# A change to a kernel

A Trainium2 kernel in raw Bass. Each change is traced through the code before it is run; then its result is given, and at the end why.

## The inputs

From the reference program:

~~~python
D_MODEL = 1024
BATCH = 1
SEQ = 512
DEPTH = 2
CTX_LEN = 256
GRID_W = 64
N_EVEN = (DEPTH + 1) // 2
N_ODD = DEPTH // 2
N_MOD = 9
D_FF = 2816
NORM_EPS = 1e-6
NEG_INF = -1e30
ROPE_BASE = 10000.0
NA_HEADS = 8
NA_HD = 64
NA_WIN_H = 8
NA_WIN_W = 16
NA_QB_W = 16
NA_KB_W = NA_QB_W + NA_WIN_W
NA_PROJ = 3 * NA_HEADS * NA_HD
DN_HEADS = 4
DN_DK = 128
DN_DV = 128
DN_CONV = 5
DN_CHUNK = 64
DN_QKV = DN_HEADS * (2 * DN_DK + DN_DV)
DN_PROJ = DN_QKV + DN_HEADS * DN_DV + 4 * DN_HEADS
EVEN_PROJ = NA_PROJ + DN_PROJ
EVEN_MIX_W = NA_HEADS * NA_HD + DN_HEADS * DN_DV
SWA_HEADS = 16
SWA_KV_HEADS = 4
SWA_HD = 64
SWA_WINDOW = 128
SWA_BLOCK = 128
ODD_PROJ = (SWA_HEADS + 2 * SWA_KV_HEADS) * SWA_HD
ODD_MIX_W = SWA_HEADS * SWA_HD
kernel_name = "hybrid_na_deltanet_swa_prefix_dit"
_drawn_inputs = setup_inputs
def setup_inputs(seed: int = 0) -> dict:
    key = jax.random.key(seed)
    ks = jax.random.split(key, 20)
    f32 = jnp.float32
    def nrm(k, shape, fan_in, gain=1.0):
        return jax.random.normal(k, shape, f32) * (gain * fan_in ** -0.5)
    dt = jnp.exp(jax.random.uniform(ks[14], (N_EVEN, 2, DN_HEADS), f32, math.log(1e-3), math.log(1e-1)))
    return {
        "x": jax.random.normal(ks[0], (BATCH, SEQ, D_MODEL), f32),
        "c": jax.random.normal(ks[1], (BATCH, D_MODEL), f32),
        "ctx": jax.random.normal(ks[2], (BATCH, CTX_LEN, D_MODEL), f32),
        "c_ctx": jax.random.normal(ks[3], (D_MODEL,), f32),
        "ada_w": nrm(ks[4], (DEPTH, D_MODEL, N_MOD * D_MODEL), D_MODEL, 0.5),
        "ada_b": 0.02 * jax.random.normal(ks[5], (DEPTH, N_MOD * D_MODEL), f32),
        "norm_g": 1.0 + 0.02 * jax.random.normal(ks[6], (DEPTH, 3, D_MODEL), f32),
        "ffn_w_up": nrm(ks[7], (DEPTH, 2, D_MODEL, 2 * D_FF), D_MODEL),
        "ffn_w_down": nrm(ks[8], (DEPTH, 2, D_FF, D_MODEL), D_FF),
        "even_w_in": nrm(ks[9], (N_EVEN, D_MODEL, EVEN_PROJ), D_MODEL),
        "even_w_out": nrm(ks[10], (N_EVEN, EVEN_MIX_W, D_MODEL), EVEN_MIX_W),
        "na_rpb": 0.1 * jax.random.normal(ks[11], (N_EVEN, NA_HEADS, 2 * NA_WIN_H - 1, 2 * NA_WIN_W - 1), f32),
        "dn_conv_w": nrm(ks[12], (N_EVEN, DN_CONV, DN_QKV), DN_CONV),
        "dn_a_log": jnp.log(jax.random.uniform(ks[13], (N_EVEN, 2, DN_HEADS), f32, 1.0, 16.0)),
        "dn_dt_bias": dt + jnp.log(-jnp.expm1(-dt)),
        "dn_norm_w": 1.0 + 0.02 * jax.random.normal(ks[15], (N_EVEN, DN_DV), f32),
        "odd_w_in": nrm(ks[16], (N_ODD, D_MODEL, ODD_PROJ), D_MODEL),
        "odd_w_out": nrm(ks[17], (N_ODD, ODD_MIX_W, D_MODEL), ODD_MIX_W),
        "swa_sink": jax.random.normal(ks[18], (N_ODD, SWA_HEADS), f32),
        "final_norm_g": 1.0 + 0.02 * jax.random.normal(ks[19], (D_MODEL,), f32),
    }
def setup_inputs(seed=0):
    import zlib
    import numpy as np
    out = dict(_drawn_inputs(seed))
    spreads = {}
    factors = {'norm_g': 7.243,
     'na_rpb': 23.609,
     'dn_norm_w': 8.0,
     'swa_sink': 8.0,
     'final_norm_g': 8.127}
    for name, (base, spread) in spreads.items():
        noise = np.random.default_rng([zlib.crc32(name.encode()), seed]).standard_normal(out[name].shape)
        drawn = base * np.exp(spread * noise) if base else spread * noise
        out[name] = __import__('jax').numpy.asarray(drawn.astype(out[name].dtype))
    for name, factor in factors.items():
        out[name] = (out[name] * factor).astype(out[name].dtype)
    return out
~~~

## The kernel

This version passes the check below. Parts that the changes do not touch are left out, as marked.

~~~python
import numpy as np
import concourse.bass as bass
from concourse import mybir
from contextlib import ExitStack
D = 1024
T_LAT, T_CTX = 512, 256
T = T_LAT + T_CTX
P = 128
KD = D // P
DEPTH = 2
N_MOD = 9
D_FF = 2816
# ... lines 13 to 17 left out
HD = 64
GRID_W, ROWS = 64, T_LAT // 64
NA_PROJ = 3 * NA_HEADS * HD
DN_QKV = DN_HEADS * 3 * P
CONV = 5
RAW_SLOTS, SPLIT_SLOTS = 4, 3
ADA_BUFS = 3
ADA_FIRST = KD
ADA_LAG = 4
# ... lines 27 to 33 stand in the diff
TU = T + 2
AT = 512 - TU // 2 + 1
U_CTX, U_LAT = 1, 1 + T_CTX
def segments(layer, f):
    return [LAT] if (layer, f) == (DEPTH - 1, 1) else [LAT, CTX]
def ffn_products(layer, f):
    items = []
    j = 0
    for part, n in enumerate(PARTS):
# ... lines 43 to 82 left out
def attention_products(units):
    items = []
    for k in range(len(units) + PT_LAG):
        late = units[k - PT_LAG:k - PT_LAG + 1] if k >= PT_LAG else []
        items += [("PT", u) for u in late]
        items += [("S", u) for u in units[k:k + 1]]
        items += [("O", u) for u in late]
# ... lines 90 to 95 stand in the diff
    return u % (4 if u < 24 else 2) == (3 if u < 24 else 1)
def even_products():
    s = [("proj", 0, w, i) for w in ("dq", "dk", "dv") for i in range(4)] + [("proj", 0, "ab", 0)]
# ... lines 99 to 101 left out
    for i, x in enumerate([("proj", 0, w, i) for w in ("nq", "nk", "nv") for i in range(4)]):
        s += [x] + norms[i:i + 1] + ([("cum",)] if x == ("proj", 0, "nv", 2) else [])
    both = lambda kind, *r: [(kind, r[0], d, *r[1:]) for d in range(2)]
# ... lines 105 to 148 left out
def build(nc, a, out, items):
# ... lines 150 to 154 left out
    number = {x: i for i, x in enumerate(items)}
    plan = ada_plan(items)
    ada_order = ada_chunks(0, [0]) + [c for i in sorted(plan) for c in plan[i]]
    ada_no = {c: n for n, c in enumerate(ada_order)}
    term_no = {c[:2]: n for n, c in enumerate([c for c in ada_order[ADA_FIRST:] if c[2] == KD - 1])}
    on_dve = lambda n: 2 * n
    norm_no = {x: i for i, x in enumerate([x for x in items if x[0] == "norm"])}
    glu_no = {x[1:]: i for i, x in enumerate([x for x in items if x[0] == "up"])}
    no = {kind: {x: i for i, x in enumerate([x for x in items if x[0] == kind])} for kind in {x[0] for x in items}}
    conv_no = {x: i for i, x in enumerate([x for x in items if x[0] == "proj" and x[2] in ("dq", "dk", "dv")])}
    stage_no = {x: i for i, x in enumerate([x for x in items if x[0] == "proj" and x[2] in ("z", "nq", "nk", "nv")])}
    odd_no = {x: i for i, x in enumerate([x for x in items if x[0] == "proj" and x[1] == 1])}
    pt_act_no = {x: i + 1 for i, x in enumerate([x for x in items if x[0] == "PT" and not 16 <= x[1] < 24])}
    proj_order = [x for x in items if x[0] == "proj" and x[1] == 0]
    res_no = {x: i for i, x in enumerate([x for x in items if x[0] in RESIDUAL])}
    squares = {}
    residuals = []
    for x in items:
        if x[0] in RESIDUAL:
            residuals.append(x)
        elif x[0] == "norm" and residuals:
            for i, y in enumerate(residuals[-KD:]):
# ... lines 177 to 187 left out
    with ExitStack() as ctx:
        def sb(name, shape, dt=f32):
            return ctx.enter_context(nc.sbuf_tensor(name, shape, dt))
# ... lines 191 to 196 left out
        ada_w = [sb(f"ada_w{i}", [P, D]) for i in range(ADA_BUFS)]
        cb = sb("cb", [P, 2, D])
        ada_b = sb("ada_b", [P, DEPTH, N_MOD, KD])
        norm_g = sb("norm_g", [P, DEPTH * 3 + 1, KD])
        mod = sb("mod", [P, DEPTH, N_MOD, KD, 2])
        mean_w = sb("mean_w", [P, P])
        ones_w = sb("ones_w", [P, P])
        ident = sb("ident", [P, P])
        eps = sb("eps", [P, 1])
# ... lines 206 to 212 stand in the diff
        rstd = sb("rstd", [P, TU])
        oss = sb("oss", [P, STEPS, 4])
        sink8 = sb("sink8", [P, 16])
        rpb_s = sb("rpb_s", [P, 63])
        smx, snb, sden, srec = (sb(n, [P, 56, 2]) for n in ("smx", "snb", "sden", "srec"))
        def region(name):
            guard = ExitStack()
            return guard, lambda n, shape, dt=f32: guard.enter_context(nc.sbuf_tensor(n, shape, dt))
        guard_u, ub = region("u")
        uh = ub("uh", [P, KD, TU], f32r)
        ul = ub("ul", [P, KD, TU], f32r)
        guard, tb = region("start")
        scale_w = [tb(f"scale_w{i}", [P, D]) for i in range(KD)]
        ada_start = [tb(f"ada_start{i}", [P, D]) for i in range(ADA_FIRST)]
        guard.close()
# ... lines 228 to 236 stand in the diff
        o_acc = db("o_acc", [P, STEPS, 4 * P])
        masks = db("masks", [P, 8, P])
        couple = db("couple", [P, LEVELS - 2, HALF])
# ... lines 240 to 245 left out
        guard.close()
        guard, nb = region("neighbourhood")
        nqk = nb("nqk", [P, 2, 4, T])
# ... lines 249 to 255 stand in the diff
        guard.close()
        guard_u.close()
        guard, ob = region("windowed")
        sq_q = ob("sq_q", [P, KD, T_LAT])
        sw_k, sw_vt = ob("sw_k", [P, 2, T]), ob("sw_vt", [P, STEPS, 2 * P])
        guard_r, rb = region("rotary")
        sw_v = rb("sw_v", [P, 2, T])
        rope_c, rope_s = rb("rope_c", [P, T_LAT]), rb("rope_s", [P, T_LAT])
# ... lines 264 to 270 stand in the diff
        guard, wb = region("deltanet work")
        dE, dEM, dEQ, dA, dAT, dQS = ([wb(f"{n}{i}", [P, 4, P]) for i in range(4)] for n in ("dE", "dEM", "dEQ", "dA", "dAT", "dQS"))
        guard.close()
# ... lines 274 to 277 left out
        zt = [t[:, 0:4 * P] for t in (std, sumsq, sq[0], sq[1])]
# ... lines 279 to 285 left out
        bias = [ada_w[i][:, :].rearrange("p (a k) -> p a k", a=2) for i in range(3)]
# ... lines 287 to 295 left out
        psum = ctx.enter_context(nc.psum_tensor("psum", [P, 4096], f32))
# ... lines 297 to 309 left out
        product_done = sem("product_done")
# ... lines 311 to 323 left out
        (o_summed, o_std, o_inv, o_normed, dny_read, dny_hi, dny_lo) = (sem("dn_" + n) for n in
            "o_summed o_std o_inv o_normed y_read y_hi y_lo".split())
# ... lines 326 to 328 left out
        masks_loaded, table_made, bias_made, nv_loaded, nqk_loaded, m8_loaded, rope_loaded = (sem(n) for n in
            "masks_loaded table_made bias_made nv_loaded nqk_loaded m8_loaded rope_loaded".split())
        bias_loaded = [sem(f"bias_loaded{i}") for i in range(3)]
        rpb_loaded, rpb_scaled, rpb_stored, bias_masked, bias_zeroed = (sem(n) for n in
            "rpb_loaded rpb_scaled rpb_stored bias_masked bias_zeroed".split())
# ... lines 334 to 342 stand in the diff
        def work(x):
            return 2 * (x[1] % 2) + x[2]
        def group(x):
# ... lines 346 to 352 left out
        def released(x):
# ... lines 354 to 364 left out
                return [(r_ready, group(x) - 1), (qs_ready, group(x) - 1)]
            if kind == "S":
                return [(max_done, 2 * x[1] + 2)]
            if kind == "O":
                return [(y_lo, group_of(x[1]) + 1)]
            if kind == "PT":
                return [(pt_dve, n)] + ([(pt_act, pt_act_no[x])] if x in pt_act_no else [])
            if kind == "cum":
                return [(cum_read, 2)]
            if kind == "rows":
                return [(rows_ready, 1)]
            if kind == "dnT":
                return [(at_ready, 2 * n), (qk_ready, n)]
            return [({"norm": std_ready, "l2": l2_std,
                      "cum": cum_read, "dnA": lmat_done, "dnN": n_ready, "dnY": y_ready, "dnX": x_ready, "dnV": kd_ready,
                      "dnU": vn_ready, "dnO": o_ready, "dny": dny_read, "vt": v_read, "rope": rope_done, "abt": ab_read}[kind], n)]
# ... lines 381 to 408 left out
        tenants, before = {}, {}
# ... lines 410 to 419 left out
        def banks_of(x):
            return psum[:, 512 * place[x][0]:512 * sum(place[x])]
# ... lines 422 to 491 left out
        def width(u):
            return P * len(attention(u, 0)[2])
        def scores(x, a_):
            pair = banks_of(x)
            return pair[:, 1024 * a_:1024 * a_ + width(x[1])] if x[1] >= 24 else pair[:, 512 * a_:512 * a_ + width(x[1])]
        def prob(u, a_):
            return prob_e[u % PROBS][:, a_, 0:width(u)] if u < 24 else prob_o[u % PROBS][:, a_, 1:1 + width(u)]
        def added(u, a_):
            if u < 16:
                return bias[u % 3][:, a_, :]
            if u < 24:
                return bias[0][:, 0, 2 * P:4 * P]
            return wmask[[0, 1, 1, 2][(u - 24) // KD]]
# ... lines 505 to 511 stand in the diff
        def group_bank(x):
            u = x[1]
            return banks_of(x) if u < 24 else banks_of(x)[:, 256 * (u % 4 // 2):256 * (u % 4 // 2) + 256]
# ... lines 515 to 570 left out
        def _(sp):
# ... lines 572 to 637 left out
            for x in items:
# ... lines 639 to 710 left out
                if x[0] == "S" and 1 <= x[1] < 14:
                    sp.wait_ge(max_done, 2 * x[1])
# ... lines 713 to 725 left out
        def _(pool):
            nc.gpsimd.memset(eps[:, :], EPS).then_inc(eps_set, 1)
            nc.gpsimd.memset(rstd[:, 0:1], 1.0).then_inc(ones_set, 1)
            nc.gpsimd.memset(rstd[:, TU - 1:TU], 1.0).then_inc(ones_set, 1)
            done = [FUSED]
            def split_up_to(n_slots):
                while done[0] < min(n_slots, len(slots)):
                    n = done[0]
                    _, k, w = slots[n]
                    pool.wait_ge(lo_split, n)
                    pool.wait_ge(hi_split, n + 1)
# ... lines 737 to 745 stand in the diff
                    pool.wait_ge(rpb_loaded, 16)
                    nc.gpsimd.tensor_scalar(rpb_s[0:120, :], rpb_s[0:120, :], float(HD) ** 0.5, 1.0, ALU.mult, ALU.mult) \
                        .then_inc(rpb_scaled, 1)
                if x[0] == "dnA":
# ... lines 750 to 753 left out
                    nc.gpsimd.tensor_tensor(below_tile(x[1], d), decay_tile(x[1], d), over_heads(STRICT[d]), ALU.mult).then_inc(em_ready, 1)
# ... lines 755 to 757 left out
                elif x[0] == "dnT":
                    d, n, b = x[2], group(x), work(x)
                    pool.wait_ge(a_ready, n + 1)
                    nc.gpsimd.tensor_tensor(dX[b][:, :, :], dA[b][:, :, :], over_heads(LEVEL[d]), ALU.mult).then_inc(x1_ready, 1)
                    pool.wait_ge(at_ready, 2 * n + 1)
                    pool.wait_ge(eq_ready, n + 1)
                    nc.gpsimd.tensor_tensor(dY[b][:, :, :], dAT[b][:, :, :], over_heads(LEVEL[1 - d]), ALU.mult).then_inc(y1_ready, 1)
                elif x[0] == "proj" and x[1] == 0:
# ... lines 766 to 777 left out
                    if n == 13:
# ... lines 779 to 781 left out
                        for i in range(3):
                            nc.gpsimd.memset(bias[i][:, :, 2 * P:4 * P], 0.0).then_inc(bias_zeroed, 1)
                if x[0] == "S":
                    u = x[1]
                    if u >= 24:
                        if u == 24:
                            pool.wait_ge(sink_scaled, 1)
                            pool.wait_ge(rope_done, 10)
                            pool.wait_ge(v_read, 7)
                        if u >= 24 + PROBS:
# ... lines 792 to 801 stand in the diff
            def split_up_to(n_slots):
                while done[0] < min(n_slots, len(slots)):
                    n = done[0]
# ... lines 805 to 808 left out
                    nc.scalar.activation(wh[n % SPLIT_SLOTS][:, 0:k * w], raw[n % RAW_SLOTS][:, 0:k * w],
                                         ACT.Copy).then_inc(hi_split, 1)
                    done[0] += 1
            def square(m, i):
                k = KD * m + i
                if k >= 2:
# ... lines 815 to 823 stand in the diff
                        act.wait_ge(o_summed, j)
                    for hd in range(4):
                        ins = nc.scalar.activation(o_square[hd], o_acc[:, DNY[j], P * hd:P * hd + P], ACT.Square,
                                                   accum_out=oss[:, j, hd:hd + 1])
                    ins.then_inc(o_summed, 1)
            def o_roots(first, last):
                act.wait_ge(o_summed, last)
                nc.scalar.activation(oss[:, first:last, :], oss[:, first:last, :], ACT.Sqrt, bias=eps[:, :],
                                     scale=1.0 / P).then_inc(o_std, 1)
            def decay_factor(st, d):
# ... lines 834 to 837 left out
                nc.scalar.activation(t, t, ACT.Exp, scale=-1.0).then_inc(decay_ready, 1)
            def y_high(x):
                u = x[1]
                act.wait_ge(product_done, number[x] + 1)
                dst, src = y_target(uh if u < 24 else ah, u), y_source(group_bank(x), u)
                for k in range(dst.shape[1]):
                    ins = nc.scalar.activation(dst[:, k], src[:, k], ACT.Copy)
                ins.then_inc(y_hi, 1)
# ... lines 846 to 849 left out
            def late_high(x, q):
# ... lines 851 to 858 left out
                for v, (lo, hi) in enumerate((LAT, CTX)):
                    ins = nc.scalar.activation(high[:, q, u_cols(lo, hi)], h[:, q, lo:hi], ACT.Copy,
                                               scale=mod[:, m // 3, 3 * (m % 3) + 1, q, v:v + 1])
# ... lines 862 to 866 left out
            def finish_product(x):
# ... lines 868 to 924 left out
                elif x[2] == "v":
                    for (lo, hi), t, b in parts:
                        ins = nc.scalar.activation(sw_v[:, x[3], lo:hi], t, ACT.Identity, bias=b)
                    ins.then_inc(odd_read, 1)
                else:
                    r = rope_no(x)
                    if r >= 2:
                        act.wait_ge(rope_done, r - 1)
# ... lines 933 to 937 left out
                    nc.scalar.activation(to, t, ACT.Identity, bias=b).then_inc(odd_read, 1)
            def gates():
# ... lines 940 to 942 left out
                nc.scalar.activation(sp_e[:, :, :], sp_a[:, :, :], ACT.Exp, scale=-1.0).then_inc(gate_chain, 1)
                nc.scalar.activation(ea[:, :], rows[:, 0:8], ACT.Exp).then_inc(gate_chain, 1)
                act.wait_ge(gate_chain, 3)
                nc.scalar.activation(sp_a[:, :, :], sp_e[:, :, :], ACT.Ln, bias=1.0).then_inc(gate_chain, 1)
# ... lines 947 to 966 left out
            for x in items:
                i = number[x]
                split_up_to(sum(number[y] <= i + 2 for y, _, _ in slots))
                if x[0] == "norm":
# ... lines 971 to 975 left out
                    if x == final:
                        nc.scalar.activation(std[:, 0:T_LAT // P], banks_of(x).rearrange("p (t c) -> p t c", c=512)[:, :, 0], ACT.Sqrt,
                                             bias=eps[:, :]).then_inc(std_ready, 1)
                        continue
                    nc.scalar.activation(std[:, 0:last], banks_of(x)[:, 0:last], ACT.Sqrt,
                                         bias=eps[:, :]).then_inc(std_ready, 1)
# ... lines 982 to 990 left out
                elif x[0] == "l2":
# ... lines 992 to 995 left out
                    nc.scalar.activation(l2_root, banks_of(x)[:, 0:T], ACT.Sqrt, bias=eps[:, :]).then_inc(l2_std, 1)
                elif x[0] == "cum":
                    act.wait_ge(product_done, i + 1)
                    nc.scalar.activation(eg[:, :, :], banks_of(x)[:, 0:48].rearrange("p (t c) -> p t c", c=8), ACT.Exp)
                    nc.scalar.activation(egl[:, :, :], banks_of(x)[:, 48:96].rearrange("p (t c) -> p t c", c=8),
                                         ACT.Exp).then_inc(cum_read, 1)
                    act.wait_ge(cum_scaled, 2)
                    nc.scalar.activation(kdec[:, :, :], kdec[:, :, :], ACT.Exp).then_inc(cum_scaled, 1)
                elif x[0] == "dnA" and x[1] == 0:
                    decay_factor(0, x[2])
                elif x[0] == "dnT":
                    act.wait_ge(product_done, i + 1)
                    nc.scalar.activation(dAT[work(x)][:, :, :], pair4(banks_of(x), 0), ACT.Copy).then_inc(at_ready, 1)
# ... lines 1009 to 1012 left out
                elif x[0] == "dnY":
                    d, k, b = x[2], x[3], work(x)
                    act.wait_ge(product_done, i + 1)
                    if k < LEVELS - 1:
                        nc.scalar.activation(dY[b][:, :, :], pair4(banks_of(x), 0), ACT.Copy).then_inc(y_ready, 1)
                    else:
                        nc.scalar.activation(dY[b][even_part[d], :, odd_part[d]], quarter(x)[even_part[d]], ACT.Copy).then_inc(y_ready, 1)
                elif x[0] == "dnK":
                    d, tile, b = x[2], SCAN[x[2]][x[1]], work(x)
                    act.wait_ge(product_done, i + 1)
                    for hd in range(4):
                        ins = nc.scalar.activation(dQS[b][:, hd, :], pair4(banks_of(x), 1)[:, hd, :], ACT.Copy,
                                                   scale=eg[:, tile, 4 * d + hd:4 * d + hd + 1])
                    ins.then_inc(qs_ready, 1)
                elif x[0] == "dnU":
                    act.wait_ge(product_done, i + 1)
                    nc.scalar.activation(dVn[work(x)][:, :, :], pair4(banks_of(x), 0), ACT.Copy).then_inc(vn_ready, 1)
                elif x[0] == "vt":
                    act.wait_ge(product_done, i + 1)
                    if x[1] == 0:
# ... lines 1033 to 1035 left out
                        w = 512 * (tiles.stop - tiles.start)
                        nc.scalar.activation(v_tile[:, tiles, :].rearrange("p c f -> p (c f)"), banks_of(x)[:, 0:w], ACT.Copy).then_inc(v_read, 1)
                    else:
                        nc.scalar.activation(sw_vt[:, 3 * x[2]:3 * x[2] + 3, :].rearrange("p c f -> p (c f)"),
# ... lines 1040 to 1056 stand in the diff
                        act.wait_ge(product_done, i + 1)
                        if u == 0:
                            act.wait_ge(dny_lo, 2)
# ... lines 1060 to 1068 stand in the diff
                    act.wait_ge(convolved, 12)
                    if j >= 2:
                        act.wait_ge(product_done, number[l2_items[j - 2]] + 1)
                    nc.scalar.activation(l2_sq[j % 2], dqkv[:, j // 4, j % 4, :], ACT.Square).then_inc(l2_squared, 1)
# ... lines 1073 to 1086 left out
                if x in dny_split_at:
# ... lines 1088 to 1090 left out
                    nc.scalar.activation(uh[:, 4:8, u_tile(DNY[j])], y_tile(DNY[j]), ACT.Copy).then_inc(dny_hi, 1)
# ... lines 1092 to 1100 left out
        def _(dve):
            def add_square(m, i):
                k = KD * m + i
                dve.wait_ge(squared, k + 1)
                if i == 0:
                    w = segs_of(norm_items[m])[-1][1]
                    nc.vector.tensor_copy(sumsq[:, 0:w], sq[0][:, 0:w]).then_inc(sq_summed, 1)
                else:
                    dve.wait_ge(sq_summed, k)
                    w = segs_of(norm_items[m])[-1][1]
                    nc.vector.tensor_tensor(sumsq[:, 0:w], sumsq[:, 0:w], sq[i % 2][:, 0:w], ALU.add).then_inc(sq_summed, 1)
# ... lines 1112 to 1131 left out
            def scale_product(x):
# ... lines 1133 to 1135 left out
                if x[0] == "proj" and late_proj[x[1]].index(x) >= 2:
# ... lines 1137 to 1143 left out
                    else:
                        dve.wait_ge(odd_read, odd_no[y] + 1)
                rows_ = slice(0, 16 if x[2] == "ab" else P)
                t, bank = out_tile(x)[rows_], banks_of(x)[rows_]
                if lat_only(x):
                    nc.vector.tensor_tensor(t[:, 0:T_LAT + 2], bank[:, U_LAT - 1:TU], rstd[rows_, U_LAT - 1:TU], ALU.mult).then_inc(scaled, 1)
                else:
                    nc.vector.tensor_tensor(t[:, :], bank[:, AT:AT + TU], rstd[rows_, :], ALU.mult).then_inc(scaled, 1)
# ... lines 1152 to 1186 left out
            def gates():
# ... lines 1188 to 1191 left out
                nc.vector.scalar_tensor_tensor(out=decay[:, :, :], in0=decay[:, :, :], scalar=-1.0,
                                               in1=ea[:, :].unsqueeze(1).to_broadcast([P, STEPS, 8]),
                                               op0=ALU.mult, op1=ALU.mult).then_inc(gates_ready, 1)
            def start_gains(k):
                dve.wait_ge(start_product_done, k + 1)
                nc.vector.tensor_scalar(mod[:, 0, 1, k, :], start_bank(k), scale_one[:, k:k + 1], norm_g[:, 0, k:k + 1],
                                        ALU.add, ALU.mult).then_inc(start_gain, 1)
# ... lines 1199 to 1211 left out
            def o_norms(first, last):
                for j in range(first, last):
                    oa = o_acc[:, DNY[j], :].rearrange("p (h e) -> p h e", e=P)
                    nc.vector.tensor_tensor(oa, oa, oss[:, j, :].unsqueeze(2).to_broadcast([P, 4, P]), ALU.mult).then_inc(o_normed, 1)
            def y_low(j):
                dve.wait_ge(dny_hi, j + 1)
                nc.vector.tensor_tensor(ul[:, 4:8, u_tile(DNY[j])], y_tile(DNY[j]), uh[:, 4:8, u_tile(DNY[j])].bitcast(f32),
                                        ALU.subtract).then_inc(dny_lo, 1)
# ... lines 1220 to 1278 left out
            def ada_chunk(c, between=None):
# ... lines 1280 to 1287 left out
                for v in range(2):
# ... lines 1289 to 1292 left out
                    nc.vector.scalar_tensor_tensor(out=product[:, :], in0=w[:, :], scalar=1.0, in1=cb[:, v, :],
                                                   op0=ALU.mult, op1=ALU.mult,
                                                   accum_out=mod[:, layer, t, j, v:v + 1]).then_inc(ada_summed, 1)
            def inverse(u):
                dve.wait_ge(exp_done, 2 * u + 2)
                nc.vector.reciprocal(srec[:, u, :], sden[:, u, :]).then_inc(inv_done, 1)
            def ada_term(layer, t):
# ... lines 1300 to 1305 left out
                if t % 3 == 1:
                    nc.vector.scalar_tensor_tensor(out=dst, in0=dst, scalar=1.0, in1=spread_out(norm_g[:, 3 * layer + t // 3, :]),
                                                   op0=ALU.add, op1=ALU.mult).then_inc(mod_ready, 1)
                else:
                    nc.vector.tensor_scalar(dst, dst, 1.0 if t in (0, 3, 5, 6) else 0.5, None, ALU.mult).then_inc(mod_ready, 1)
# ... lines 1311 to 1329 left out
            for x in items:
# ... lines 1331 to 1345 left out
                elif x[0] == "spread":
                    dve.wait_ge(product_done, i + 1)
                    dve.wait_ge(lo_split, len(slots))
                    for k in range(KD):
                        nc.vector.scalar_tensor_tensor(out=y_out[k], in0=h[:, k, 0:T_LAT], scalar=norm_g[:, 3 * DEPTH, k:k + 1],
                                                       in1=banks_of(x)[:, 0:T_LAT], op0=ALU.mult, op1=ALU.mult).then_inc(out_ready, 1)
# ... lines 1352 to 1363 left out
                elif x[0] == "l2":
# ... lines 1365 to 1371 left out
                    nc.vector.scalar_tensor_tensor(out=qk, in0=l2_inverse, scalar=float(P) ** -0.5 if j < 4 else 1.0, in1=qk,
                                                   op0=ALU.mult, op1=ALU.mult).then_inc(l2_done, 1)
                elif x[0] == "cum":
# ... lines 1375 to 1379 left out
                    nc.vector.scalar_tensor_tensor(out=nbe[:, :, :], in0=beta[:, :, :], scalar=-1.0, in1=eg[:, :, :],
                                                   op0=ALU.mult, op1=ALU.mult).then_inc(cum_read, 1)
# ... lines 1382 to 1390 left out
                elif x[0] == "dnT":
# ... lines 1392 to 1394 left out
                    nc.vector.tensor_tensor(dQK[b][:, :, :], pair4(banks_of(x), 1), query_tile(x[1], d), ALU.mult).then_inc(qk_ready, 1)
                elif x[0] == "dnN":
# ... lines 1397 to 1399 left out
                    if k == 1:
                        nc.vector.tensor_tensor(rotated(dN[b][:, :, :], 2), pair4(banks_of(x), 0).rearrange("p h (g l) -> p h g l", l=8),
                                                over_heads(LEVEL[d] + 1).rearrange("p h (g l) -> p h g l", l=8), ALU.mult).then_inc(n_ready, 1)
                    elif k < LEVELS - 1:
                        if k == 2 and x[1] == 0:
                            dve.wait_ge(rotate_loaded, 32)
                        nc.vector.tensor_tensor(dNI[d][o].rearrange("p h (b x r) -> p h b x r", b=2, x=2)[:, :, :, d],
                                                quarter(x)[o].rearrange("p h (r b) -> p h b r", b=2),
                                                couple[o, k - 2, :].rearrange("p (b r) -> p b r", b=2).unsqueeze(1)
                                                .to_broadcast([HALF, 4, 2, HALF // 2]), ALU.mult).then_inc(n_ready, 1)
                    else:
                        nc.vector.tensor_scalar(dN[b][o, :, e], quarter(x)[o], -1.0, None, ALU.mult).then_inc(n_ready, 1)
# ... lines 1412 to 1415 left out
                elif x[0] == "dnV":
                    d, tile, b = x[2], SCAN[x[2]][x[1]], work(x)
                    dve.wait_ge(product_done, i + 1)
                    nc.vector.tensor_tensor(dVb[b][:, :, :], pair4(banks_of(x), 0), per_head(beta, tile, d), ALU.mult).then_inc(vb_ready, 1)
                    if x[1] < LAST:
                        dve.wait_ge(cum_scaled, 3)
                        nc.vector.tensor_tensor(dKd[b][:, :, :], pair4(banks_of(x), 1), per_head(kdec, tile, d),
                                                ALU.mult).then_inc(kd_ready, 1)
# ... lines 1424 to 1435 left out
                elif x[0] == "dny":
# ... lines 1437 to 1439 left out
                    nc.vector.scalar_tensor_tensor(out=y_tile(t), in0=pair4(banks_of(x), 0), scalar=dn_w[:, :],
                                                   in1=zt[j % len(zt)].rearrange("p (k q) -> p k q", q=P),
                                                   op0=ALU.mult, op1=ALU.mult).then_inc(dny_read, 1)
                elif x[0] == "rope":
# ... lines 1444 to 1449 left out
                    nc.vector.tensor_tensor(dst, banks_of(x)[:, 0:T_LAT], rope_s[:, :], ALU.mult).then_inc(rope_mul, 1)
                    nc.vector.tensor_tensor(xr, xr, rope_c[:, :], ALU.mult).then_inc(rope_mul, 1)
                    dve.wait_ge(rope_mul, 2 * r + 2)
# ... lines 1453 to 1460 stand in the diff
                    if u < 16:
                        dve.wait_ge(bias_loaded[u % 3], 16 * (u // 3 + 1))
                    if u == 24:
                        dve.wait_ge(wmask_loaded, 48)
                        nc.vector.tensor_scalar(sink8[:, :], rows[:, 24:40], float(HD) ** 0.5, None, ALU.mult).then_inc(sink_scaled, 1)
                        dve.wait_ge(sink_scaled, 1)
                    for a_ in range(2):
                        col = 2 * tile_of(u) + a_
                        nc.vector.tensor_tensor_reduce(out=prob(u, a_), in0=scores(x, a_), in1=added(u, a_), scale=1.0,
                                                       scalar=-3.0e38 if u < 24 else sink8[:, col:col + 1], op0=ALU.add, op1=ALU.max,
# ... lines 1471 to 1487 stand in the diff
                    high, low = (uh, ul) if u < 24 else (ah, al)
                    dst, src, hi = y_target(low, u), y_source(group_bank(x), u), y_target(high, u)
                    for k in range(dst.shape[1]):
                        ins = nc.vector.tensor_tensor(dst[:, k], src[:, k], hi[:, k].bitcast(f32), ALU.subtract)
                    ins.then_inc(y_lo, 1)
# ... lines 1493 to 1528 left out
        def _(pe):
# ... lines 1530 to 1558 left out
            for x in items:
# ... lines 1560 to 1612 left out
                elif x in slot_of:
# ... lines 1614 to 1622 left out
                    if x[0] == "out" and x[2] == 0:
                        pe.wait_ge(y_lo, 6 if x[1] == 0 else 22)
                        pe.wait_ge(dny_lo, STEPS)
# ... lines 1626 to 1667 left out
                elif x[0] == "dnN":
# ... lines 1669 to 1672 left out
                    else:
                        pe.wait_ge(x_ready, no["dnX"][("dnX", x[1], d, k - 1)] + 1)
# ... lines 1675 to 1683 left out
                elif x[0] == "dnY":
                    d, k, n, b = x[2], x[3], group(x), work(x)
                    pe.wait_ge(n_ready, no["dnN"][("dnN",) + x[1:]] + 1)
# ... lines 1687 to 1698 left out
                elif x[0] == "dnX":
                    b = work(x)
                    pe.wait_ge(y_ready, no["dnY"][("dnY",) + x[1:]] + 1)
# ... lines 1702 to 1718 left out
                elif x[0] == "dnU":
# ... lines 1720 to 1723 left out
                    pe.wait_ge(y_ready, no["dnY"][("dnY", x[1], d, LEVELS - 1)] + 1)
# ... lines 1725 to 1744 left out
                elif x[0] == "vt":
# ... lines 1746 to 1752 left out
                    else:
                        pe.wait_ge(odd_read, odd_no[("proj", 1, "v", 1)] + 1)
# ... lines 1755 to 1760 left out
                elif x[0] == "rope":
                    r = x[1]
                    pe.wait_ge(odd_read, odd_no[rope_items[r]] + 1)
# ... lines 1764 to 1766 left out
                elif x[0] == "S":
# ... lines 1768 to 1770 left out
                    if u == 24:
                        pe.wait_ge(rope_done, 10)
                    heads = [attention(u, a_) for a_ in range(2)]
                    for part in range(len(heads[0][1])):
                        for a_ in range(2):
                            col, n, k = heads[a_][1][part]
                            ins = nc.tensor.matmul(scores(x, a_)[:, col:col + n], heads[a_][0], k, start=True, stop=True)
                    ins.then_inc(product_done, 1)
                elif x[0] == "PT":
                    u, n = x[1], width(x[1]) // P
                    for a_, normed_by in ((0, p0_normed), (1, p1_normed)):
                        pe.wait_ge(normed_by, u + 1)
# ... lines 1783 to 1788 stand in the diff
                    for signal in released(("PT", u)):
                        pe.wait_ge(*signal)
                    pe.wait_ge(v_read, 7 if u >= 24 else 5)
                    values = [attention(u, a_)[2] for a_ in range(2)]
                    n = len(values[0])
                    for c in range(n):
                        for a_ in range(2):
                            ins = nc.tensor.matmul(out_bank(x)[HD * a_:HD * a_ + HD, :], values[a_][c], probT(u)[:, n * a_ + c, :],
# ... lines 1797 to 1885 left out
    items = schedule()
# ... lines 1887 to 1894 left out
~~~

## The check

Each version is built for the chip and then run in the instruction-level simulator with its race detector on. The run must end, and the outputs must be finite and agree with the reference within bounds. A version can fail by a data race, a semaphore race, a deadlock, NaN or inf, wrong values, a read of memory that it has not written, or a refusal by the build. The simulator fills memory that was never written with NaN and refuses most reads of bytes that still belong to an earlier tile.

## Change 1, to the kernel above

~~~diff
--- before.py
+++ after.py
@@ -27,7 +27,7 @@
 RAW_LEAD = 2
 FUSED = 3
 NEG = -1e30
-PT_LAG = 2
+PT_LAG = 3
 PROBS = PT_LAG + 1
 V_TILES = 9
 LATE_NORMS = (0, 1, 2, 3, 4, 5)
@@ -90,6 +90,10 @@
     return items
 def group_of(u):
     return u // 4 if u < 24 else 6 + (u - 24) // 2
+def first_unit(u):
+    return 0 if u < 24 else 24
+def last_unit(u):
+    return 23 if u < 24 else 55
 def first_of_group(u):
     return u % (4 if u < 24 else 2) == 0
 def last_of_group(u):
@@ -206,7 +210,8 @@
         rows = sb("rows", [P, 40])
         conv_w = sb("conv_w", [P, 12, CONV])
         dn_w = sb("dn_w", [P, 1])
-        sq = [sb(f"sq{i}", [P, TU]) for i in range(2)]
+        sq_both = sb("sq", [P, 2 * TU])
+        sq = [sq_both[:, TU * i:TU * i + TU] for i in range(2)]
         c_cols, scale_one = sb("c_cols", [P, KD, 2]), sb("scale_one", [P, KD])
         sumsq = sb("sumsq", [P, T])
         std = sb("std", [P, T])
@@ -228,9 +233,12 @@
         guard, fb = region("ffn")
         ah = fb("ah", [P, KD, TU], f32r)
         al = fb("al", [P, KD, TU], f32r)
-        sg = [fb(f"sg{i}", [P, TU]) for i in range(2)]
-        af = [fb(f"af{i}", [P, TU]) for i in range(2)]
         ada_product = fb("ada_product", [P, D])
+        guard_g, gb = region("gates")
+        sg = [gb(f"sg{i}", [P, TU]) for i in range(2)]
+        af = [gb(f"af{i}", [P, TU]) for i in range(2)]
+        guard_g.close()
+        last_prob_o = fb("last_prob_o", [P, 2, 5 * P + 2])
         guard.close()
         guard, db = region("deltanet")
         dqkv = db("dqkv", [P, 3, DN_HEADS, T])
@@ -249,7 +257,8 @@
         guard_v, vb = region("neighbourhood values")
         nv = vb("nv", [P, 4, T])
         guard_v.close()
-        prob_e = [nb(f"prob_e{i}", [P, 2, 4 * P]) for i in range(PROBS)]
+        prob_e = [nb(f"prob_e{i}", [P, 2, 4 * P]) for i in range(PROBS - 1)]
+        prob_e += [sq_both[:, 0:2 * 4 * P].rearrange("p (a k) -> p a k", a=2)]
         nb("o_acc_unread", [P, 4, 4 * P])
         probT_e = nb("probT_e", [P, 8, P])
         v_tile = nb("v_tile", [P, V_TILES, 4 * P])
@@ -264,7 +273,7 @@
         rope_x = [rb(f"rope_x{i}", [P, T_LAT]) for i in range(2)]
         rope_p = rb("rope_p", [P, P])
         guard_r.close()
-        prob_o = [ob(f"prob_o{i}", [P, 2, 5 * P + 2]) for i in range(PROBS)]
+        prob_o = [ob(f"prob_o{i}", [P, 2, 5 * P + 2]) for i in range(PROBS - 1)] + [last_prob_o]
         probT_o = ob("probT_o", [P, 10, P])
         guard.close()
         start_product = ada_w[2]
@@ -334,9 +343,9 @@
         raw_bias_loaded = [sem(f"raw_bias_loaded{i}") for i in range(2)]
         bias_stored = [sem(f"bias_stored{i}") for i in range(2)]
         sink_scaled, sink_set, wmask_loaded = sem("sink_scaled"), sem("sink_set"), sem("wmask_loaded")
-        (max_done, neg_max, exp_done, p0_normed, p1_normed, pt_act, pt_dve, inv_done, y_hi, y_lo, v_read, odd_read, rope_mul,
+        (max_done, neg_max, exp_done, p0_normed, p1_normed, pt_first, pt_act, pt_dve, inv_done, y_hi, y_lo, v_read, odd_read, rope_mul,
          rope_done) = (sem("at_" + n) for n in
-            "max_done neg_max exp_done p0_normed p1_normed pt_act pt_dve inv_done y_hi y_lo v_read odd_read rope_mul rope_done".split())
+            "max_done neg_max exp_done p0_normed p1_normed pt_first pt_act pt_dve inv_done y_hi y_lo v_read odd_read rope_mul rope_done".split())
         abs_done = sem("dn_abs_done")
         spilled_by = [sem(f"spilled_by{i}") for i in range(2)]
         out_ready, out_stored = sem("out_ready"), sem("out_stored")
@@ -505,7 +514,7 @@
         def probT(u):
             return (probT_e if u < 24 else probT_o)[:, 0:2 * width(u) // P, :]
         def dve_tiles(u):
-            return 8 if width(u) == 5 * P else 4
+            return 4
         def out_bank(x):
             u = x[1]
             return banks_of(x)[:, P * (u % 4):P * (u % 4) + P]
@@ -737,9 +746,10 @@
                     nc.gpsimd.tensor_tensor(wl[n % SPLIT_SLOTS][:, 0:k * w], raw[n % RAW_SLOTS][:, 0:k * w],
                                             wh[n % SPLIT_SLOTS][:, 0:k * w].bitcast(f32), ALU.subtract).then_inc(lo_split, 1)
                     done[0] += 1
-            def norm_second(u):
+            def norm_heads(u):
                 pool.wait_ge(inv_done, u + 1)
-                nc.gpsimd.tensor_scalar(prob(u, 1), prob(u, 1), srec[:, u, 1:2], 1.0, ALU.mult, ALU.mult).then_inc(p1_normed, 1)
+                for a_, normed in ((0, p0_normed), (1, p1_normed)):
+                    nc.gpsimd.tensor_scalar(prob(u, a_), prob(u, a_), srec[:, u, a_:a_ + 1], 1.0, ALU.mult, ALU.mult).then_inc(normed, 1)
             for x in items:
                 split_up_to(sum(number[y] <= number[x] + 2 for y, _, _ in slots))
                 if x == ("norm", 0):
@@ -792,10 +802,10 @@
                             pool.wait_ge(exp_done, 2 * (u - PROBS) + 2)
                         t = tile_of(u)
                         nc.gpsimd.tensor_copy(prob_o[u % PROBS][:, :, 0:1], sink8[:, 2 * t:2 * t + 2].unsqueeze(2)).then_inc(sink_set, 1)
-                    if u not in (0, 24):
-                        norm_second(u - 1)
-                elif x[0] == "PT" and x[1] in (22, 54):
-                    norm_second(x[1] + 1)
+                    if u != first_unit(u):
+                        norm_heads(u - 1)
+                elif x[0] == "PT" and x[1] == last_unit(x[1]) + 1 - PT_LAG:
+                    norm_heads(last_unit(x[1]))
         @block.scalar
         def _(act):
             done = [0]
@@ -815,9 +825,10 @@
                     act.wait_ge(sq_summed, k - 1)
                 w = segs_of(norm_items[m])[-1][1]
                 nc.scalar.activation(sq[i % 2][:, 0:w], h[:, i, 0:w], ACT.Square).then_inc(squared, 1)
-            def norm_first(u):
-                act.wait_ge(inv_done, u + 1)
-                nc.scalar.activation(prob(u, 0), prob(u, 0), ACT.Copy, scale=srec[:, u, 0:1]).then_inc(p0_normed, 1)
+            def exponential(u, a_):
+                p = prob(u, a_) if u < 24 else prob_o[u % PROBS][:, a_, 0:width(u) + 1]
+                nc.scalar.activation(p, p, ACT.Exp, bias=snb[:, u, a_:a_ + 1], scale=float(HD) ** -0.5,
+                                     accum_out=sden[:, u, a_:a_ + 1]).then_inc(exp_done, 1)
             def o_squares(first, last):
                 for j in range(first, last):
                     if j:
@@ -1040,17 +1051,14 @@
                                              banks_of(x)[:, 0:6 * P], ACT.Copy).then_inc(v_read, 1)
                 elif x[0] == "S":
                     u = x[1]
-                    if u not in (0, 24):
-                        norm_first(u - 1)
-                    if u not in (0, 1, 24, 25) and last_of_group(u - 2):
-                        y_high(("O", u - 2))
+                    if u - PT_LAG >= first_unit(u) and last_of_group(u - PT_LAG):
+                        y_high(("O", u - PT_LAG))
                     act.wait_ge(neg_max, u + 1)
                     if u >= 24:
                         act.wait_ge(sink_set, u - 23)
-                    for a_ in range(2):
-                        p = prob(u, a_) if u < 24 else prob_o[u % PROBS][:, a_, 0:width(u) + 1]
-                        nc.scalar.activation(p, p, ACT.Exp, bias=snb[:, u, a_:a_ + 1], scale=float(HD) ** -0.5,
-                                             accum_out=sden[:, u, a_:a_ + 1]).then_inc(exp_done, 1)
+                    exponential(u, 0)
+                    if u + 1 < first_unit(u) + PT_LAG:
+                        exponential(u, 1)
                 elif x[0] == "PT":
                     u = x[1]
                     if x in pt_act_no:
@@ -1060,9 +1068,9 @@
                         lo, hi = dve_tiles(u), 2 * width(u) // P
                         nc.scalar.activation(probT(u)[:, lo:hi, :], banks_of(x)[:, lo * P:hi * P].rearrange("p (c q) -> p c q", q=P),
                                              ACT.Copy).then_inc(pt_act, 1)
-                    if u in (22, 54):
-                        norm_first(u + 1)
-                elif x in (("O", 23), ("O", 55)):
+                    if u + PT_LAG - 1 <= last_unit(u):
+                        exponential(u + PT_LAG - 1, 1)
+                elif x[0] == "O" and last_of_group(x[1]) and x[1] + PT_LAG > last_unit(x[1]):
                     y_high(x)
                 if x[0] in ("proj", "l2") and l2_after(x) is not None:
                     j = l2_after(x)
@@ -1453,8 +1461,6 @@
                     nc.vector.tensor_tensor(dst, dst, xr, ALU.add).then_inc(rope_done, 1)
                 elif x[0] == "S":
                     u = x[1]
-                    if u not in (0, 24):
-                        inverse(u - 1)
                     dve.wait_ge(product_done, i + 1)
                     if u == 0:
                         dve.wait_ge(bias_zeroed, 3)
@@ -1471,17 +1477,22 @@
                                                        accum_out=smx[:, u, a_:a_ + 1]).then_inc(max_done, 1)
                     dve.wait_ge(max_done, 2 * u + 2)
                     nc.vector.tensor_scalar(snb[:, u, :], smx[:, u, :], -float(HD) ** -0.5, None, ALU.mult).then_inc(neg_max, 1)
+                    if u != first_unit(u):
+                        inverse(u - 1)
                 elif x[0] == "PT":
                     u = x[1]
                     if u == 0:
                         y_low(dny_low_at[x])
                         dve.wait_ge(dny_lo, 2)
-                    dve.wait_ge(product_done, i + 1)
+                    if x in pt_act_no:
+                        dve.wait_ge(pt_first, pt_act_no[x])
+                    else:
+                        dve.wait_ge(product_done, i + 1)
                     n = dve_tiles(u)
                     nc.vector.tensor_copy(probT(u)[:, 0:n, :], banks_of(x)[:, 0:n * P].rearrange("p (c q) -> p c q", q=P)) \
                         .then_inc(pt_dve, 1)
-                    if u in (22, 54):
-                        inverse(u + 1)
+                    if u == last_unit(u) + 1 - PT_LAG:
+                        inverse(last_unit(u))
                 elif x[0] == "O" and last_of_group(x[1]):
                     u = x[1]
                     dve.wait_ge(y_hi, group_of(u) + 1)
@@ -1783,6 +1794,8 @@
                         for c in range(n):
                             ins = nc.tensor.transpose(pair[:, P * (n * a_ + c):P * (n * a_ + c + 1)],
                                                       prob(u, a_)[:, P * c:P * c + P], ident[:, :])
+                            if x in pt_act_no and n * a_ + c + 1 == dve_tiles(u):
+                                ins.then_inc(pt_first, 1)
                     ins.then_inc(product_done, 1)
                 elif x[0] == "O":
                     u = x[1]
~~~

### Trace

1. Hunks in order.
- `PT_LAG` 2→3, so `PROBS` 3→4; changes the item order and every `u % PROBS` slot.
- New helpers `first_unit` (0/24), `last_unit` (23/55).
- `sq` becomes two views of `sq_both` [P, 2·770].
- ffn region: `sg`, `af` move to a sub-region after `ada_product`; `last_prob_o` [P,2,642] is allocated over their bytes.
- `prob_e`: three tensors plus `sq_both[:, 0:1024]`.
- `prob_o`: three tensors plus `last_prob_o`.
- New semaphore `pt_first`.
- `dve_tiles` is 4 always (was 8 for width 640).
- Pool: `norm_heads` scales both heads, increments `p0_normed`, `p1_normed`.
- Pool: call sites of `norm_heads` (S u, and PT 21 / 53).
- Act: `norm_first` removed, `exponential(u, a_)` added.
- Act S: `y_high` lag, head 0 Exp, head 1 Exp only for the first two units.
- Act PT: head 1 Exp of u+2; tail `y_high`.
- DVE S: `inverse(u-1)` moves from the start to the end.
- DVE PT: waits `pt_first`; tail `inverse` at 21 / 53.
- PE PT: the fourth transpose increments `pt_first`.

2. Item order with lag 3: S0, S1, S2, PT0, S3, O0, PT1, S4, O1, …, PT20, S23, O20, PT21, O21, PT22, O22, PT23, O23. Step k holds PT(k-3), S(k), O(k-3).

3. `exp_done` order on Act. S0: e(0,0), e(0,1) since 1<3. S1: e(1,0), e(1,1) since 2<3. S2: e(2,0) only. PT0: e(2,1). S3: e(3,0). PT1: e(3,1). Last: PT21 gives e(23,1) as 21+2 ≤ 23; PT22 gives none. The count 2u+2 still marks both heads of u, so `dve.wait_ge(exp_done, 2 * u + 2)` keeps its meaning. e(u,1) follows `act.wait_ge(neg_max, u + 1)` in S u on the same queue, so `snb` is written.

4. Deadlock? Act e(2,1) sits behind `act.wait_ge(product_done, i + 1)` of PT0. PE PT0 needs `p0_normed`, `p1_normed` ≥ 1, from Pool `norm_heads(0)` at S1, which needs `inv_done` ≥ 1, from DVE at the end of S1, needing `exp_done` ≥ 2 from Act S0. All earlier. Middle trip: PT10 needs `norm_heads(10)` at S11, `inverse(10)` at DVE end of S11, e(10,1) at Act PT8, which precedes S11. Act S11 waits `neg_max` ≥ 12, which DVE increments before `inverse(10)`. Tail: DVE PT21 `inverse(23)` waits `exp_done` ≥ 48, from Act PT21, which waits only for PE PT21. Pool PT21 then runs `norm_heads(23)`. No cycle forms here.

5. `y_high` order. In S u: u-3 ∈ {3,7,11,15,19} at u = 6…22. Tail: O x with x+3 > 23 and last of group: 23 only; six increments, groups 0–5. Odd: u-3 odd in 25…51 at S28…S54 (14 calls), tail O53 and O55 (53+3 > 55): 16 calls, total 22, matching `pe.wait_ge(y_lo, … 22)`. At Act S6, `y_high(O3)` waits for PE O3, which follows PE S6 and waits `pt_dve` ≥ 4, `pt_act`; DVE PT3 precedes DVE S6. Act's wait resolves; DVE's O3 wait on `y_hi` follows it.

6. The `pt_first` increment. The loop runs `for c in range(n)` inside `a_`, and fires when `n * a_ + c + 1 == 4`. For width 640, n = 5: a_=0, c=3. For width 512, n = 4: a_=0, c=3. None is the last transpose, so no instruction carries both `pt_first` and `product_done`. For u in 16..23, `added` is 256 wide, n = 2, the fourth transpose is the last, but those units are excluded by `x in pt_act_no`. One increment per unit in `pt_act_no`, whose numbers start at 1: `dve.wait_ge(pt_first, pt_act_no[x])` is met by its own unit. The Trainium skill, "TensorE: Matmul & The Clock Gate", states matmuls end in program order, so tiles 0–3 are written at that increment.

7. PSUM banks under `pt_first`. DVE reads `banks_of(x)[:, 0:512]`: four fp32 tiles of 128 columns, 2048 bytes, exactly the first bank, as `banks_of` starts at a multiple of 512. PE goes on with tile 4 onward at column 512, the second bank. DVE against PE: different banks.

8. Act against DVE. Act reads columns `lo * P` = 512 to `hi * P`: 1024 or 1280, banks 2 and 3 of the item, after `product_done`. DVE holds only bank 1. The Trainium skill, "PSUM — Partial Sum Buffer", forbids two engines on one bank and quadrant, reads included; the split at 512 keeps them apart.

9. `probT` reuse. For the units in `pt_act_no`, DVE now writes `probT(u)[:, 0:4]` after `pt_first` only. The previous reader is PE O(u-1), issued before PT u; completion in program order of matmuls means the `pt_first` increment of PT u follows O(u-1). Act's write waits `product_done` of PT u. For u = 0 the `dny_lo` ≥ 2 waits remain.

10. `prob` slot reuse. DVE S u writes slot u%4 after `product_done` of S u. The last reader is PE PT(u-4), at step u-1, before S u on PE. Pool's `norm_heads(u-4)` precedes that PT by the `normed_by` waits. Column 0 of `prob_o`: Pool waits `exp_done` ≥ 2(u-4)+2, covering e(u-4,1). For u=28: 50, the count after unit 24's two Exps (48+2).

11. `prob_e[3]` on `sq_both[0:1024]` covers `sq[0]` and `sq[1][0:254]`; `zt` uses `sq[0][0:512]` and `sq[1][0:512]`. First write: DVE S3. Readers of `zt` are DVE "dny" ops. The `dny_lo` ≥ 2 wait at PT0 and the constant `STEPS` at "out" raise the question whether later "dny" items, and the writes of `zt`, fall among the attention items. With six tiles and `j % len(zt)` over four buffers, `zt[2]`, `zt[3]` serve j = 2, 3. If those items lie after S3 the overlap would corrupt or race. The lines placing "dny" among the S items and writing `zt` are left out. `l2_sq` and `o_square` definitions are left out too. After attention, Act `square` writes `sq` behind "out" products, which follow PT23 on PE.

12. `last_prob_o`: bytes after `ah`, `al` (2·24640) and `ada_product` (4096), at offset 53376 from the ffn start, which lies past `uh`/`ul` (49280). The windowed region starts at the u-region start: `sq_q` 16384, `sw_k` 6144, `sw_vt` 6144, three `prob_o` 15408, `probT_o` 5120: 49200 ≤ 49280, so it stays below `ah`. A fourth `prob_o` would not fit, which accounts for the placement. `last_prob_o` needs 5136 bytes inside the 12320 of `sg`/`af`. First writes: Pool column 0 at S27, DVE columns 1… at S27; each read column is written first under that name. Column 641 is never read. Earlier `sg`/`af` users are FFN items, ordered through the later projections and `rope_done` ≥ 10. Whether `out_tile` uses `sg`/`af` during projections is left out; projections finish before S24's `rope_done` and `v_read` waits.

13. Space: ffn size unchanged, `prob_e` and `prob_o` keep three tensors; no growth. PSUM placement for the new order comes from left-out lines.

14. Legality and removed waits. Pool `tensor_scalar` on SBUF `prob(u, 0)` with pointer `srec`: no PSUM operand. Removing `norm_first` drops Act's `inv_done` wait; Act's later writes go to `sden[:, u]`, one column pair per unit, never reused, and to `prob` slots gated by `neg_max`. DVE at S u no longer waits `exp_done` first; its slot write is covered by step 10, and `smx`, `snb` are per unit.

15. Weighing. No fault follows from the printed lines: counts match, no wait cycle forms, banks split at 512. The riskiest new access is DVE's early PSUM read, closed by `dve.wait_ge(pt_first, pt_act_no[x])` with the bank boundary; the open point is `prob_e[3]` over `zt`, decided in left-out lines, which would show as a race. The forecast is a pass.

Verdict before the run: it passes the check (chance of passing: 66 in 100).

### Result

The version passed the check. It also gave the right result on a Trainium2 chip.

## Why change 1 passed

A near version failed with a data race:

~~~text
PsumBankConflict: PSUM bank conflict (core 0): DVE READ(psum) and the earlier PE WRITE(psum) both use PSUM bank 4, partitions 0-31, and nothing orders them: the earlier instruction is PE instruction #6316 and engine DVE is only synchronized with PE instructions through #6314.
Prior Instruction I-17543 :  PE Matmult out=[dt.float32@psum_set+2432:[[4096, 128], [1, 128]]] in=[dt.float32@ident_set:[[128, 128], [1, 128]], dt.float32@prob_e0_set+640:[[1024, 128], [1, 128]]] start_tensor_calc=True stop_tensor_calc=True is_transpose=True tile_size=(128, 128) tile_position=(0, 0)  update:S[product_done]++1
[cut]
~~~

From that version to this one (the hunks that bear on the fault; 3 others are left out):

~~~diff
--- before.py
+++ after.py
@@ -513,6 +514,6 @@
         def probT(u):
             return (probT_e if u < 24 else probT_o)[:, 0:2 * width(u) // P, :]
-        def head_tiles(u):
-            return width(u) // P
+        def dve_tiles(u):
+            return 4
         def out_bank(x):
             u = x[1]
@@ -1483,6 +1485,9 @@
                         y_low(dny_low_at[x])
                         dve.wait_ge(dny_lo, 2)
-                    dve.wait_ge(pt_first, no["PT"][x] + 1)
-                    n = head_tiles(u)
+                    if x in pt_act_no:
+                        dve.wait_ge(pt_first, pt_act_no[x])
+                    else:
+                        dve.wait_ge(product_done, i + 1)
+                    n = dve_tiles(u)
                     nc.vector.tensor_copy(probT(u)[:, 0:n, :], banks_of(x)[:, 0:n * P].rearrange("p (c q) -> p c q", q=P)) \
                         .then_inc(pt_dve, 1)
@@ -1790,6 +1795,6 @@
                             ins = nc.tensor.transpose(pair[:, P * (n * a_ + c):P * (n * a_ + c + 1)],
                                                       prob(u, a_)[:, P * c:P * c + P], ident[:, :])
-                        if a_ == 0:
-                            ins.then_inc(pt_first, 1)
+                            if x in pt_act_no and n * a_ + c + 1 == dve_tiles(u):
+                                ins.then_inc(pt_first, 1)
                     ins.then_inc(product_done, 1)
                 elif x[0] == "O":
~~~

The most fragile place is DVE's early read of the transpose PSUM while PE is still transposing. The Trainium skill, "PSUM — Partial Sum Buffer", states the rule: two engines must not use one bank and quadrant at once, even at different columns.

With `dve_tiles` at `return 4`, DVE reads columns 0–511, one 2 KiB bank. `n * a_ + c + 1 == dve_tiles(u)` puts `pt_first` on the transpose that fills that bank, so later transposes and Act's copy start at column 512. Units 16–23 have four tiles in all and wait on `product_done`.

The near version split per head: `head_tiles` and `if a_ == 0`. In the message, PE writes `psum_set+2432` = 2048 + 384, tile 3 of bank 4, from `prob_e0_set+640` = 512 + 128, head 1's second chunk. Tile 3 = n + 1 gives n = 2, so the unit is likely u = 16 (slot 0). DVE read tiles 0–1, synchronized only through #6314, likely head 0's last transpose, while #6316 wrote the same bank. By the skill page this raises `PSUM_COLLISION` on a chip when the two accesses overlap in time; no chip run of the near version is shown.

Before this change, DVE waited on `product_done` for every PT item, which covered all transposes.

The trace in hindsight. The forecast was right. Steps 6 to 8 decided it: the fourth transpose closes the first bank at column 512, and units 16–23 are excluded by `x in pt_act_no`, exactly where the near version failed. One clause of step 4 is false: it says Act PT21 waits for PE PT21, but unit 21 is not in `pt_act_no`, so Act skips `act.wait_ge(product_done, i + 1)` there and issues `exponential(23, 1)` with no wait in that branch. The conclusion that no cycle forms still holds. Recounted and correct: 6 + 14 + 2 = 22 `y_high` calls, 48 and 50 for `exp_done`, 49200 and 53376 bytes.

Step 11 left the overlap of `prob_e[3]` with `zt` to left-out lines. Step 12 rested on left-out lines for `out_tile`, step 13 for PSUM placement. The pass settles all three for this schedule, and the chip gave the right result.

To carry over. When a reader of PSUM is released before the producer's last matmul or transpose, check for every tile width that the remaining writes land in another bank or quadrant, or wait for the read; where the tiles follow one another, as here, the first of these means that its columns end on a 512-column fp32 bank boundary. Where the tiles of both heads lie in one bank, as for units 16–23, the reader needs a wait that covers the final write, unless the remaining writes wait for the read.
